# A change to a kernel

A Trainium2 kernel in raw Bass. Each change is traced through the code before it is run; then its result is given, and at the end why.

## The inputs

From the reference program:

~~~python
D_MODEL = 1024
BATCH = 1
SEQ = 512
DEPTH = 2
D_BRANCH = 512
M_HEADS = 4
M_HEAD_DIM = D_BRANCH // M_HEADS
M_CHUNK = 64
M_CONV = 4
R_BLOCKS = 8
R_BLOCK_DIM = D_BRANCH // R_BLOCKS
R_CONV = 4
R_C = 8.0
A_HEADS = 8
A_HEAD_DIM = D_BRANCH // A_HEADS
IDX_HEADS = 8
IDX_DIM = 64
TOPK_MAX = 256
Q_BLOCK = 128
ROPE_THETA = 10000.0
D_FF = 3 * D_MODEL
FFN_CONV = 3
EPS = 1e-6
IN_SPLITS = (
    2 * D_BRANCH,
    D_BRANCH,
    D_BRANCH,
    M_HEADS,
    M_HEADS,
    D_BRANCH,
    D_BRANCH,
    D_BRANCH,
    D_BRANCH,
    D_BRANCH,
    IDX_HEADS * IDX_DIM,
    IDX_DIM,
    IDX_HEADS,
    3 * D_MODEL,
)
N_IN = sum(IN_SPLITS)
CHUNK = 64
D_RWKV = D_MODEL // 2
HEAD_SIZE = 64
N_HEADS = D_RWKV // HEAD_SIZE
D_DECAY_LORA = max(32, int(round(1.8 * D_MODEL ** 0.5 / 32)) * 32)
D_AAA_LORA = max(32, int(round(1.8 * D_MODEL ** 0.5 / 32)) * 32)
D_MV_LORA = max(32, int(round(0.7 * D_MODEL ** 0.5 / 32)) * 32)
D_POOL = D_MODEL // 2
N_MOD = 6 * D_MODEL
def setup_inputs(seed=0):
    out = dict(first_inputs(seed))
    for name, value in second_inputs(seed + 1).items():
        if name != "x":
            out[name + "_2"] = value
    return out
def setup_inputs(seed=0):
    import zlib
    import numpy as np
    out = dict(_drawn_inputs(seed))
    spreads = {}
    factors = {'mlstm_conv_b': 5.5,
     'mlstm_i_bias': 64.0,
     'mlstm_norm': 5.305,
     'rglru_b_a': 44.713,
     'rglru_b_x': 23.775,
     'ffn_conv_b': 3.239,
     'norm_final': 2.729,
     'v_down_2': 2.987,
     'mu_v_2': 7.021,
     'w_up_2': 8.0,
     'a0_2': 8.0,
     'v0_2': 64.0,
     'v_up_2': 2.956,
     'k_k_2': 15.22,
     'k_a_2': 4.192,
     'lnx_g_2': 10.987,
     'lnx_b_2': 60.595,
     'pool_scale_2': 9.388,
     'norm_ffn': 4.118,
     'norm2_g_2': 3.491}
    for name, (base, spread) in spreads.items():
        noise = np.random.default_rng([zlib.crc32(name.encode()), seed]).standard_normal(out[name].shape)
        drawn = base * np.exp(spread * noise) if base else spread * noise
        out[name] = __import__('jax').numpy.asarray(drawn.astype(out[name].dtype))
    for name, factor in factors.items():
        out[name] = (out[name] * factor).astype(out[name].dtype)
    return out
~~~

## The kernel

This version passes the check below. Parts that the changes do not touch are left out, as marked.

~~~python
import math
from collections import namedtuple
from contextlib import ExitStack, contextmanager
import numpy as np
import concourse.bass as bass
from concourse import mybir
FP32 = mybir.dt.float32
FP32R = mybir.dt.float32r
ALU = mybir.AluOpType
ACT = mybir.ActivationFunctionType
AX = mybir.AxisListType
P = 128
# ... lines 13 to 15 left out
KD = D // P
ST = S // P
DB = 512
BT = DB // P
SLOT = 256
M_HEADS = 4
A_HEADS = 8
# ... lines 23 to 31 left out
CH = 64
# ... lines 33 to 79 left out
    def sem(self, name):
        if name not in self.sems:
            if name not in self.idle and self.made < self.MOST:
                self.idle[name] = self.ctx.enter_context(self.nc.semaphore(name))
                self.made += 1
            self.sems[name] = self.idle.pop(name if name in self.idle else next(iter(self.idle)))
        if name not in self.used and not name.startswith(self.LASTING):
            self.used.append(name)
        return self.sems[name]
# ... lines 89 to 94 left out
        last = [n for n in nums if n + 1 not in nums]
# ... lines 96 to 99 left out
        self.used = []
        self.nc.all_engine_barrier()
Parts = namedtuple("Parts", "sp pe act dve")
ParamParts = namedtuple("ParamParts", "sp pe clear dve cols_ok")
# ... lines 104 to 110 stand in the diff
        self.core = core
        self.raw = core.sb("w_raw", [P, 2, 2048])
        self.hi = core.sb("w_hi", [P, 2, 2048], FP32R)
        self.lo = core.sb("w_lo", [P, 2, 2048], FP32R)
# ... lines 115 to 121 left out
    def load(self, sp, u, parts):
        for s in (0, 1):
            if not (isinstance(u, int) and u == 0):
                sp.wait_ge(self.split[s], u)
            for n, (dst, src) in enumerate(parts[s]):
                sp.dma_start(dst, src).then_inc(self.extra[s] if n else self.loaded[s], 16)
    def round(self, act, u, s, view, n_extra):
# ... lines 129 to 131 left out
        if not (isinstance(u, int) and u == 0):
# ... lines 133 to 144 left out
class Schedule:
# ... lines 146 to 159 left out
    def hi(self, act, u, s):
        view, extra = (lambda b: b), 0
        if isinstance(u, int):
            if u == self.end:
                return
            sec = self.section(u)
            view = sec.view[s]
            if sec.dmas[s] > 1:
                extra = self.extra[sec.name][s]
        self.ring.round(act, u, s, view, extra)
    def lo(self, dve, u, s):
        view = (lambda b: b)
        if isinstance(u, int):
            if u == self.end:
                return
            view = self.section(u).view[s]
        self.ring.rest(dve, u, s, view)
    def load(self, sp, names, more=True):
        at = [s.name for s in self.sections].index(names[0])
        secs = self.sections[at:at + len(names)]
        after = self.sections[at + len(names):at + len(names) + 1] if more else []
        for n, sec in enumerate(secs):
            if n:
                self.load_pair(sp, sec, 0)
            if sec.pairs == 2:
                self.load_pair(sp, sec, 1)
            elif sec.pairs > 2:
                with sp.Fori(1, sec.pairs) as i:
                    self.load_pair(sp, sec, i)
        for sec in after:
            self.load_pair(sp, sec, 0)
# ... lines 191 to 195 left out
class Kernel:
# ... lines 197 to 206 left out
        self.core = core = Core(nc, ctx)
        self.ring = Ring(core)
        self.x = core.sb("x", [P, KD, S])
        self.hi = core.sb("act_hi", [P, KD, S], FP32R)
        self.lo = core.sb("act_lo", [P, KD, S], FP32R)
# ... lines 212 to 214 left out
        flat = core.sb("arena", [P, 52 * S + 16])
        self.arena = flat[:, 0:52 * S].rearrange("p (a n) -> p a n", n=S)
        self.values = flat[:, 48 * S:52 * S + 16].rearrange("p (j h n) -> p j h n", j=4, h=4)
# ... lines 218 to 220 left out
        self.ps = ctx.enter_context(nc.psum_tensor("banks", [P, 8, S], FP32))
    def use(self, schedule):
        self.schedule = schedule
        self.u0 = {name[len(self.tag):]: u for name, u in schedule.u0.items() if name.startswith(self.tag)}
    def load(self, sp, names, more=True):
        self.schedule.load(sp, [self.tag + name for name in names], more)
# ... lines 227 to 241 left out
        nc, core, ps = self.nc, self.core, self.ps
# ... lines 243 to 272 left out
    def pe_feature(self, pe, u, spent=None, between=None, done=0, order=range(KD), ready=None):
        ring, hi, lo = self.ring, self.hi, self.lo
        for s in (0, 1):
# ... lines 276 to 278 left out
            for t in (0, 1):
# ... lines 280 to 284 left out
                for at, k in enumerate(order):
# ... lines 286 to 290 left out
                    if spent is not None and b == 3 and at in (1, 3):
                        last.then_inc(spent, 1)
# ... lines 293 to 296 left out
        ring, hi, lo = self.ring, self.hi, self.lo
# ... lines 298 to 306 left out
        ring, hi, lo = self.ring, self.hi, self.lo
# ... lines 308 to 323 left out
    def norm_sems(self, tag):
        sem = self.core.sem
        return NormSems(sem(tag + "x_added"), sem(tag + "squared"), sem(tag + "pair_added"), sem(tag + "summed"),
                        sem(tag + "mean"), sem(tag + "root"), sem(tag + "rstd"), sem(tag + "spread"),
                        sem(tag + "normed"), sem(tag + "act_hi"), sem(tag + "act_lo"))
    def sq(self, i):
        return self.arena[:, self.SQ + i % 4, :]
    def square_act(self, act, n, i, m, pairs=True):
        if i >= 4:
            if pairs:
                act.wait_ge(n.pair, i - 3)
# ... lines 335 to 339 left out
    def six_dve(self, dve, n, j):
        def add(to, other):
            self.nc.vector.tensor_tensor(self.sq(to), self.sq(to), self.sq(other), ALU.add).then_inc(n.pair, 1)
# ... lines 343 to 345 left out
        elif j in (1, 3):
# ... lines 347 to 363 left out
    def spread_pe(self, pe, n, rstd, bank, wait=True):
# ... lines 365 to 386 left out
    def normalise_act(self, act, n, shift=None):
        for k in range(KD):
            act.wait_ge(n.normed, k + 1)
# ... lines 390 to 395 left out
    def normalise_dve(self, dve, n, gain, shift=None):
# ... lines 397 to 408 left out
        for k in range(KD):
            if k >= 2:
                dve.drain()
            nc.vector.scalar_tensor_tensor(tmp[k % 2], x[:, k, :], gain(k), rstd, ALU.mult, ALU.mult)\
                .then_inc(n.normed, 1)
# ... lines 414 to 417 left out
        ring, nc, hi, lo = self.ring, self.nc, self.hi, self.lo
# ... lines 419 to 439 left out
    def pe_first_plain(self, pe, u, n, order, sums, spread):
        ring, nc, hi, lo = self.ring, self.nc, self.hi, self.lo
        for s in (0, 1):
# ... lines 443 to 445 left out
            for at, k in enumerate(order):
                if s == 0:
                    pe.wait_ge(n.hi, at + 1)
                for t in (0, 1):
                    b, cols = 2 * s + t, slice(t * P, t * P + P)
                    if at == 0:
                        pe.wait_ge(n.x, order.index(b) + 1)
# ... lines 453 to 462 left out
                if s == 1 and at == 0:
                    sums(pe)
                if s == 1 and at == 2:
                    spread(pe)
    def pe_second_plain(self, pe, u, order, spent):
        ring, hi, lo = self.ring, self.hi, self.lo
        for s in (0, 1):
# ... lines 470 to 475 left out
            for at, t in steps:
                b, k, cols = 2 * s + t, order[at], slice(t * P, t * P + P)
# ... lines 478 to 483 left out
                elif s == 1 and t == 1:
                    last.then_inc(spent, 1)
    def tiles(self, a, n):
        return self.arena[:, a:a + n, :]
# ... lines 488 to 494 stand in the diff
        y_hi, y_lo, tile_ok = sem("branch_hi"), sem("branch_lo"), sem("branch_tile")
        first_made = first_bank is not None
        half_lo = sem("branch_half_lo") if first_made else None
        merged, used = sem("merged"), sem("branch_bank_free")
        acc = A[:, acc_at:acc_at + KD, :]
        prod = [A[:, prod_at, :], A[:, prod_at + 1, :]]
        n_br = len(srcs)
        def act_part(act):
            for b in range(n_br):
                if b == 2:
                    act.wait_ge(ring.done[1], u + 1)
                dst = self.hi[:, 4 * (b % 2):4 * (b % 2) + 4, :]
                if b or not first_made:
                    nc.scalar.activation(dst, self.tiles(srcs[b], 4), ACT.Copy).then_inc(y_hi, 1)
# ... lines 509 to 520 stand in the diff
                    pe.wait_ge(y_lo, b + 1 - first_made)
                else:
                    pe.wait_ge(half_lo, 2)
                for s in (0, 1):
# ... lines 525 to 527 left out
                    for t in range(4):
# ... lines 529 to 531 left out
                        elif first_made:
                            if m < 4:
                                pe.wait_ge(ring.bank_free[m], u)
                            else:
                                first_bank(pe, m)
# ... lines 537 to 543 left out
        def dve_part(dve):
            def lo_of(b):
                dve.wait_ge(y_hi, b + 1 - first_made)
                hl = slice(4 * (b % 2), 4 * (b % 2) + 4)
                nc.vector.tensor_tensor(self.lo[:, hl, :], self.tiles(srcs[b], 4),
                                        self.hi[:, hl, :].bitcast(FP32), ALU.subtract).then_inc(y_lo, 1)
# ... lines 550 to 552 left out
            for b in range(n_br):
                for m in range(KD):
# ... lines 555 to 564 left out
                    else:
# ... lines 566 to 568 left out
                        if b == n_br - 1:
                            i.then_inc(merged, 1)
# ... lines 571 to 576 left out
            for m in range(4):
                dve.sem_inc(ring.bank_free[m], n_br)
        def bank_ready(pe, m):
            pe.wait_ge(used, 8 * (n_br - 1) + m + 1)
# ... lines 581 to 583 left out
class Outer:
    def __init__(self, k, tag, name, pairs, source, base=0, gate=None, first=2, cut=False):
        self.cut, self.tag = cut, tag
        self.k, self.pairs, self.source, self.base, self.gate, self.first = k, pairs, source, base, gate, first
# ... lines 588 to 591 left out
        self.order = [4, 5, 6, 7, 0, 1, 2, 3]
        self.first_order = range(KD)
# ... lines 594 to 603 left out
    def hi(self, act, i, s):
        self.k.nc.scalar.activation(self.k.hi[:, self.at(i, s), :], self.source(i, s), ACT.Copy).then_inc(self.hi_ok, 1)
    def lo(self, dve, i, s):
        k = self.k
        dve.wait_ge(self.hi_ok, i * 2 + (s + 1))
        k.nc.vector.tensor_tensor(k.lo[:, self.at(i, s), :], self.source(i, s), k.hi[:, self.at(i, s), :].bitcast(FP32),
                                  ALU.subtract).then_inc(self.lo_ok, 1)
# ... lines 611 to 649 left out
        last = self.pairs - 1
# ... lines 651 to 709 left out
    def norm(self, gain, shift=None, both=False):
        k, n, last_u = self.k, self.n, self.u0 + self.pairs
        def pe_part(pe):
# ... lines 713 to 715 left out
            pe.wait_ge(n.pair, 5)
# ... lines 717 to 749 left out
    def plain(self, gain, conditions):
        k, n, last_u = self.k, self.n, self.u0 + self.pairs
        root_wide, root_ok = k.arena[:, k.KI, :], k.core.sem(self.tag + "root_wide")
        def pe_part(pe):
            self.pe(pe, lambda i: None)
        def sums(pe):
            pe.wait_ge(n.pair, 7)
            k.sum_slot(pe, n, 0, True, True).then_inc(n.summed, 1)
# ... lines 758 to 764 stand in the diff
                act.wait_ge(n.x, i + 1)
                if i == KD - 2:
                    act.wait_ge(k.ring.done[1], last_u)
# ... lines 768 to 775 left out
        def dve_part(dve):
            def lo_of(i):
                m = self.order[i]
# ... lines 779 to 781 left out
            conditions.add(dve, 0)
            self.slot_dve(dve, 1, 0)
            conditions.add(dve, 1)
# ... lines 785 to 801 left out
    def norm_twice(self, nxt):
        k, n, last_u = self.k, self.n, self.u0 + self.pairs
        ps, nc = k.ps, k.nc
        r1, r12 = (k.token_cols(j) for j in (0, 1))
        roots = k.arena[:, k.RSTD, 0:2 * ST]
        def sums(pe, i):
            pe.wait_ge(n.squared, i + 1)
            k.sum_columns(pe, n, k.sq(i), nxt.sum_cols[:, self.order[i], :], i == 0, i == KD - 1).then_inc(n.summed, 1)
# ... lines 810 to 854 left out
class First(Kernel):
    AQ, AK, AV, QI, KI, SC, YB, T = 0, 4, 8, 12, 16, 17, 21, 25
    conv_tiles = {'mconv': 8, 'rconv': 4}
    YA, YC = QI, AQ
    MQ, MK, MO, RX, RG, MV, GATES, HID = 28, 32, 36, 40, 44, 48, 28, 28
# ... lines 860 to 930 left out
        A, w, best = self.arena, (qt + 1) * P, self.small[:, 0:8]
# ... lines 932 to 941 left out
    def branch_inputs(self, n, rope_dram, small_dram, before, after=None, raw=None):
        nc, core, ring, ps, A = self.nc, self.core, self.ring, self.ps, self.arena
        u, sem, pad = self.u0, core.sem, self.pad
# ... lines 945 to 983 left out
        cent, sq_ok, var_ok, std_ok, y_ok, yt, yt_used = (sem("centred"), sem("squared"), sem("var"), sem("std"),
# ... lines 985 to 1079 left out
        def turn_pe(pe, h):
            pe.wait_ge(y_ok, h + 1)
            if h < 2:
                pe.wait_ge(rl_ok, 8)
            elif h == 3:
                pe.wait_ge(yt_used, 2)
            for tt in range(ST):
                last = nc.tensor.transpose(ps[:, turn_bank[h], tt * P:tt * P + P], num[:, h * ST + tt, :],
                                           self.c("ident"))
            last.then_inc(yt, 1)
# ... lines 1090 to 1092 left out
        def late_turns_dve(dve):
            for h in (3, 2):
                dve.wait_ge(yt, h + 1)
# ... lines 1096 to 1206 left out
        def act_part(act):
# ... lines 1208 to 1305 left out
            for h in (0, 1):
                act.wait_ge(yt, h + 1)
# ... lines 1308 to 1313 left out
            for b in range(4):
                self.wait_tile(act, u["av"], 3)
                nc.scalar.activation(A[:, self.AV + b, :], ps[:, b, :], ACT.Copy).then_inc(ring.bank_free[b], 1)
# ... lines 1317 to 1466 left out
        def dve_part(dve):
# ... lines 1468 to 1567 left out
            for h in range(M_HEADS):
                y = A[:, self.MQ + h, :].rearrange("p (t d) -> p t d", t=ST)
                tt_(y, y, stat[:, 4 * h:4 * h + 4].unsqueeze(2).to_broadcast([P, ST, P]), ALU.mult)
                dve.drain()
                tt_(y, y, A[:, self.MO:self.MO + 4, h * P:h * P + P], ALU.mult).then_inc(y_ok, 1)
# ... lines 1573 to 1575 left out
            nc.vector.tensor_copy(A[:, self.SC, 0:P], self.c("causal_neg"))
            dve.drain()
        return Parts(sp_part, pe_part, act_part, dve_part)
    def gates_attention(self):
# ... lines 1580 to 1588 stand in the diff
        total = self.small[:, 66:98]
        SC = 64 ** -0.5
        order = [3, 2, 1, 0]
        gates_ok = sem("gates_ok")
        heads_pe, heads_dve, heads_used, heads_left = self.late_turns
        keys_ok, heads_turned = sem("turned_used"), sem("m_y_t")
        gate_out, spent, half_hi, half_lo = sem("gate_out"), sem("gate_spent"), sem("branch_half_hi"), sem("branch_half_lo")
        LEAD, HEAD_STEPS, TILE_STEPS = 4, 5, 6 * KD
        def gate_steps(pe, first, count):
            for q in range(first, first + count):
# ... lines 1599 to 1609 left out
                elif i == 5 and b == 3 and k in (1, 3):
                    last.then_inc(spent, 1)
# ... lines 1612 to 1625 left out
        def score_pe(pe, n0, p):
            qt, c = order[n0], n0 * A_HEADS + 2 * p
            n = (qt + 1) * P
            if c:
                pe.wait_ge(biased, c)
            for h in (2 * p, 2 * p + 1):
# ... lines 1632 to 1641 stand in the diff
            qt = order[n0]
            for h in range(A_HEADS):
                c = n0 * A_HEADS + h
                if h % 2 and h < A_HEADS - 1:
                    score_pe(pe, n0, (h + 1) // 2)
                pe.wait_ge(p_sum, c + 1)
                if h:
                    pe.wait_ge(pt_ok, c)
                elif n0:
                    pe.wait_ge(yt_ok, n0)
                else:
                    pe.wait_ge(heads_left, 1)
                for j in range(qt + 1):
                    last = nc.tensor.transpose(ps[:, 5, j * P:j * P + P], prob[c % 2][:, j * P:j * P + P],
# ... lines 1656 to 1681 stand in the diff
            for h in range(A_HEADS):
                c = n0 * A_HEADS + h
                act.wait_ge(negmax, c + 1)
                nc.scalar.activation(prob[c % 2][:, 0:n], prob[c % 2][:, 0:n], ACT.Exp, bias=mx[:, c % 2:c % 2 + 1],
# ... lines 1686 to 1692 stand in the diff
                for i, s in slots_done(made(n0, h - 1) if h else made(n0 - 1, A_HEADS) if n0 else 0, made(n0, h)):
                    self.schedule.hi(act, u + i + 1, s)
            a, b = made(n0 - 1, A_HEADS - 1) if n0 else 0, made(n0, A_HEADS - 1) if n0 < 3 else 24
            def sigmoid():
                act.wait_ge(gate_out, b)
                gates = self.tiles(self.GATES + a, b - a)
# ... lines 1699 to 1701 left out
            for i, s in slots_done(made(n0, A_HEADS - 1), made(n0, A_HEADS)):
                self.schedule.hi(act, u + i + 1, s)
            if n0 == 3:
                act.wait_ge(heads_used, 2)
                act.wait_ge(heads_left, 2)
                for s in (0, 1):
                    act.wait_ge(spent, s + 1)
                    nc.scalar.activation(self.hi[:, 2 * s:2 * s + 2, :], self.tiles(self.YA + 2 * s, 2), ACT.Copy)\
                        .then_inc(half_hi, 1)
                for i, s in slots_done(made(n0, A_HEADS), 24):
                    self.schedule.hi(act, u + i + 1, s)
                sigmoid().then_inc(gates_ok, 1)
        def max_dve(dve, n0, h):
            qt, c = order[n0], n0 * A_HEADS + h
            n = (qt + 1) * P
            dve.wait_ge(att, c + 1)
            if c >= 2:
                dve.wait_ge(p_t, c - 1)
            nc.vector.tensor_tensor(prob[c % 2][:, 0:n], ps[:, 4 + 3 * (h % 2), 0:n], A[:, self.SC + qt, 0:n],
                                    ALU.add).then_inc(biased, 1)
# ... lines 1722 to 1724 left out
            nc.vector.tensor_scalar(mx[:, c % 2:c % 2 + 1], mx[:, c % 2:c % 2 + 1], -SC, None, ALU.mult)                .then_inc(negmax, 1)
# ... lines 1726 to 1729 left out
        def att_dve(dve, n0):
            qt = order[n0]
            behind = [made(n0 - 1, A_HEADS - 1), made(n0 - 1, A_HEADS)] if n0 else [0, 0]
            marks = behind + [made(n0, h) for h in range(A_HEADS)]
# ... lines 1734 to 1736 left out
            for h in range(1, A_HEADS):
                max_dve(dve, n0, h)
                if n0 == 0 and h == 2:
                    self.schedule.lo(dve, u, 1)
                if n0 == 0 and h > 1:
                    self.top_rounds(dve, 1, 2 * h, 2 * h + 2)
                    dve.drain()
# ... lines 1744 to 1756 stand in the diff
            if n0 == 3:
                for s in (0, 1):
                    dve.wait_ge(half_hi, s + 1)
                    nc.vector.tensor_tensor(self.lo[:, 2 * s:2 * s + 2, :], self.tiles(self.YA + 2 * s, 2),
# ... lines 1761 to 1767 stand in the diff
        def sp_part(sp):
            self.load(sp, ["gates"])
        def pe_part(pe):
# ... lines 1771 to 1782 left out
                att_dve(dve, n0)
        return Parts(sp_part, pe_part, act_part, dve_part)
    def conditions(self, ada):
# ... lines 1786 to 1804 stand in the diff
                ins = nc.vector.scalar_tensor_tensor(acc, ada_w[:, k, :], c_act[:, k:k + 1], acc, ALU.mult, ALU.add)
            ins.then_inc(ada_used, 1)
            dve.drain()
            nc.vector.transpose(turned, acc)
# ... lines 1809 to 1821 stand in the diff
        pad_ok, conv_ok, gelu_ok = sem("up_pad_ok"), sem("up_conv_ok"), sem("gelu_ok")
        spent = sem("act_spent")
        pad = self.pad
# ... lines 1825 to 1827 left out
        LAST = 11
        def pe_part(pe):
            def between():
                params.pe(pe)
            self.pe_first_plain(pe, u, n, order, add_up, spread)
            self.pe_second_plain(pe, u + 1, order, spent)
            self.pe_feature(pe, u + 2, order=order, ready=n.lo)
            with pe.Fori(3, LAST) as i:
                self.pe_feature(pe, i + u, order=order)
            self.pe_feature(pe, u + LAST, spent, between, order=order)
        def fold(pe):
            pe.wait_ge(mod_sums, 1)
            columns = sums.rearrange("p (c r) -> p r c", r=4)
# ... lines 1841 to 1846 left out
        def gelu(act, i):
            for t in (0, 1):
                act.wait_ge(conv_ok, i * 2 + (t + 1))
# ... lines 1850 to 1856 stand in the diff
                act.wait_ge(n.normed, at + 1)
                if at < KD - 1:
                    act.wait_ge(spent, at + 1)
                else:
                    act.wait_ge(ring.done[1], u + 2)
# ... lines 1862 to 1871 stand in the diff
                        .then_inc(ring.bank_free[t], 1)
# ... lines 1873 to 1885 stand in the diff
                nc.vector.memset(pad[b][:, 0:3], 0.0)
            def rooted_pads(i):
                for t in (0, 1):
# ... lines 1889 to 1891 left out
            def rooted_values(i):
                for t in (0, 1):
                    self.wait_tile(dve, u + i, 2 + t)
                    nc.vector.tensor_tensor(A[:, self.HID + 2 * i + t, :], ps[:, 2 + t, :], root_wide, ALU.mult)\
                        .then_inc(ring.bank_free[2 + t], 1)
            def gated(i):
                for t in (0, 1):
                    dve.wait_ge(gelu_ok, 2 * i + t + 1)
                    dst = A[:, self.HID + 2 * i + t, :]
                    nc.vector.tensor_tensor(dst, dst, g[t], ALU.mult)
            def normalised():
                for at, m in enumerate(order):
                    nc.vector.scalar_tensor_tensor(normed[at], self.x[:, m, :], gain(m), root_wide, ALU.mult, ALU.mult)\
                        .then_inc(n.normed, 1)
            def lower(first, end):
                for at in range(first, end):
                    dve.wait_ge(n.hi, KD + at + 1)
                    nc.vector.tensor_tensor(self.lo[:, at, :], normed[at], self.hi[:, at, :].bitcast(FP32), ALU.subtract)\
                        .then_inc(n.lo, 1)
            def conv(i):
                for t in (0, 1):
                    dve.drain()
                    if not isinstance(i, int) or i > 1:
# ... lines 1915 to 1923 left out
            def product(i, t):
                dve.wait_ge(gelu_ok, i * 2 + (t + 1))
                self.wait_tile(dve, i + u, 2 + t)
                dst = A[:, bass.ds(i * 2 + (self.HID + t), 1), :].rearrange("p a n -> p (a n)")
                nc.vector.tensor_tensor(dst, ps[:, 2 + t, :], g[t], ALU.mult).then_inc(ring.bank_free[2 + t], 1)
# ... lines 1929 to 1939 left out
            conv(1)
            lower(4, KD)
            rooted_values(1)
# ... lines 1943 to 1962 stand in the diff
            params.dve(dve)
            self.schedule.lo(dve, u + LAST + 1, 1)
        def bank_ready(pe, m):
            if m < 4:
                pe.wait_ge(ring.bank_free[m], u + LAST + 1)
            elif m == 4:
                pe.wait_ge(mod_ok, 1)
            elif m == 5:
# ... lines 1971 to 1977 stand in the diff
        out = Outer(self, "o_", "w_out", 2, lambda i, s: self.tiles(8 + 4 * i + 2 * s, 2), base=4)
        def first_bank(pe, m):
# ... lines 1980 to 1991 stand in the diff
        self.down = Outer(self, "d_", "down", 6, hidden, cut=True)
        params = nxt.params()
        up = self.ffn_up(late, conditions, mod_at, params, self.down)
        early = self.down.early()
        def sp_part(sp):
            attention.sp(sp)
            self.load(sp, ["branch", "w_out"])
            params.sp(sp)
            self.load(sp, ["up", "down"], more=False)
        def pe_part(pe):
            attention.pe(pe)
            merge.pe(pe)
# ... lines 2004 to 2006 left out
        def act_part(act):
            attention.act(act)
            merge.act(act)
# ... lines 2010 to 2012 left out
        def dve_part(dve):
            attention.dve(dve)
            params.clear(dve)
            dve.sem_inc(self.core.sem("ada_used"), 1)
            merge.dve(dve)
# ... lines 2018 to 2021 left out
    def back_inputs(self, nxt, rope_scratch, small_dram):
        down = self.down
        down.settle()
        norm = down.norm(lambda k: nxt.col("norm_mix", k), both=True)
        inputs = nxt.branch_inputs(down.n, rope_scratch, small_dram, lambda sp: sp.wait_ge(down.lo_ok, down.slots))
        return joined(Parts(lambda sp: nxt.load_first(sp, "misc"), *norm[1:]), inputs)
    def back_scan(self, nxt, pool_w, lora_w, v_first):
        down = self.down
# ... lines 2030 to 2032 left out
        return joined(Parts(lambda sp: nxt.load_first(sp, "lora"), *norm[1:]),
                      nxt.inputs(down.n, pool_w, lora_w, lambda sp: sp.wait_ge(x_final, 1), final_x),
                      nxt.prepare(v_first), nxt.scan())
class Second(Kernel):
    R, K, V, B, KK, G, GG, YB = 0, 4, 8, 12, 16, 20, 24, 28
# ... lines 2038 to 2041 left out
    HID = 28
# ... lines 2043 to 2110 left out
    def inputs(self, n, pool_w, lora_w, x_final, final_x=None):
        nc, core, ring, ps, A = self.nc, self.core, self.ring, self.ps, self.arena
        u = self.u0
        sem = core.sem
# ... lines 2115 to 2143 left out
        def sp_part(sp):
# ... lines 2145 to 2157 left out
            sp.dma_start(self.kept_pool, self.tiles(self.YB, 4)).then_inc(pool_kept, 16)
# ... lines 2159 to 2275 left out
    def prepare(self, v_first):
        nc, core, ring, ps, A = self.nc, self.core, self.ring, self.ps, self.arena
        u = self.u0["gates_b"]
        sem = core.sem
# ... lines 2280 to 2289 left out
        T = [A[:, self.TMP + j, :] for j in range(4)]
# ... lines 2291 to 2295 left out
        def sp_part(sp):
            if self.l == 0:
                sp.wait_ge(shift_ok, 17)
                sp.dma_start(v_first, self.tiles(self.V, 4)).then_inc(vf_in, 16)
            else:
                sp.dma_start(self.tiles(self.VF, 4), v_first).then_inc(vf_in, 16)
# ... lines 2302 to 2463 left out
    def scan(self):
        nc, core, ps, A = self.nc, self.core, self.ps, self.arena
        sem = core.sem
# ... lines 2467 to 2480 left out
        last_gates = self.u0["gates_a"] + 1
        TURNS = [(src, dst, g) for src, dst in ((self.K, self.KB_TM), (self.B, self.BB_TM)) for g in range(4)]
        w_ps, w_ok, x_ps, x_ok = sem("w_ps"), sem("w_ok"), sem("x_ps"), sem("x_ok")
        r_ps, r_ok, u_ps, u_ok, y_ps, s_ps, s_ok, y_used = (sem("rhs_ps"), sem("rhs_ok"), sem("u_ps"), sem("u_ok"),
# ... lines 2485 to 2488 left out
        LEVELS = (2, 4, 8, 16, 32)
# ... lines 2490 to 2492 left out
        LAST = len(LEVELS) - 1
# ... lines 2494 to 2497 left out
        def pe_part(pe):
# ... lines 2499 to 2581 left out
            def turn(n):
                src, _, g = TURNS[n]
                pe.wait_ge(tm_used, n + 3)
                self.turn_tokens(src, g, 4 + n % 2).then_inc(tm_turned, 1)
# ... lines 2586 to 2588 left out
            for g in range(-1, 3):
# ... lines 2590 to 2595 left out
                for n in range(LAST + 1):
# ... lines 2597 to 2610 left out
                    elif n == 2:
                        for pr in (2, 3):
                            last = output(g, 0, pr)
                        last.then_inc(y_ps, 1)
# ... lines 2615 to 2645 left out
                if g >= 0:
# ... lines 2647 to 2649 left out
                    last.then_inc(y_ps, 1)
            pe.wait_ge(self.ring.split[0], last_gates + 1)
            gate = self.pe_feature_steps(last_gates, 0)
# ... lines 2653 to 2667 left out
            last.then_inc(y_ps, 1)
# ... lines 2669 to 2681 left out
            last.then_inc(y_ps, 1)
# ... lines 2683 to 2685 left out
        def act_part(act):
# ... lines 2687 to 2691 left out
            def keep_output(g, cc):
                act.wait_ge(y_ps, 2 * g + cc + 1)
# ... lines 2694 to 2718 left out
        def dve_part(dve):
# ... lines 2720 to 2746 left out
            def next_state(c):
# ... lines 2748 to 2751 left out
                tt_(as3(new), as3(new), egl[:, :, c:c + 1].to_broadcast([P, NP, CH]), ALU.mult).then_inc(s_ok, 1)
            units = lambda v, n: v.rearrange("p (u a b) -> p u a b", u=NP, b=2 * LEVELS[n])
            def w_mask(k, n, cc):
# ... lines 2755 to 2757 left out
                product = as3(ps[:, w_bank[cc], 0:256])[:, :, 0:CH // 2].rearrange("p u (a b) -> p u a b", b=LEVELS[n])
                dve.wait_ge(w_ps, 10 * k + 2 * n + cc + 1)
                tt_(out, product, level, ALU.mult).then_inc(w_ok, 1)
# ... lines 2761 to 2765 left out
            def turn(cc):
                nc.vector.transpose(XX[cc][:, 0:256], XX[cc][:, 256:512]).then_inc(xt_ok, 1)
# ... lines 2768 to 2772 left out
            for g in range(-1, 3):
# ... lines 2774 to 2802 left out
                for cc in (0, 1):
                    dve.wait_ge(x_ps, 10 * k + 2 * LAST + cc + 1)
                    tt_(half(inverse, cc), XX[cc][:, 0:256], ps[:, w_bank[cc], 256:512], ALU.subtract).then_inc(final, 1)
            dve.wait_ge(y_ps, 6)
# ... lines 2807 to 2810 left out
    def mixed(self):
        nc, core, ring, ps, A = self.nc, self.core, self.ring, self.ps, self.arena
        u = self.u0["gates_a"] + 1
        sem = core.sem
        cent, sq_ok, var_ok, root, y_ok, yt, y_out = (sem("centred"), sem("sq_tm"), sem("var"), sem("std"),
                                                      sem("y_tm"), sem("y_t"), sem("y_affine"))
        spent, half_hi, half_lo, pool_in = sem("gate_spent"), sem("branch_half_hi"), sem("branch_half_lo"), sem("pool_in")
# ... lines 2818 to 2822 left out
        def sp_part(sp):
            sp.wait_ge(keys_read, NCH)
            sp.wait_ge(sem("pool_kept"), 16)
            sp.dma_start(self.tiles(self.KK, 4), self.kept_pool).then_inc(pool_in, 16)
        def pe_part(pe):
            pe.wait_ge(y_read, NCH)
            self.pe_feature(pe, u, spent, done=1)
            pe.wait_ge(y_ok, 1)
            for pr in range(NP):
# ... lines 2832 to 2838 left out
                last.then_inc(yt, 1)
# ... lines 2840 to 2842 left out
        def act_part(act):
# ... lines 2844 to 2852 left out
            for s in (0, 1):
                act.wait_ge(spent, s + 1)
# ... lines 2855 to 2858 left out
            for pr in range(NP):
                act.wait_ge(yt, pr + 1)
# ... lines 2861 to 2863 left out
        def dve_part(dve):
# ... lines 2865 to 2878 left out
            tt_(y, y, wide(stat), ALU.mult).then_inc(y_ok, 1)
# ... lines 2880 to 2893 left out
    def gate_up(self, n, params, down):
        nc, core, ring, ps, A = self.nc, self.core, self.ring, self.ps, self.arena
        u = self.u0["gu"]
        silu_ok, used, spent = core.sem("silu_ok"), core.sem("silu_used"), core.sem("act_spent")
        g = [A[:, 0, :], A[:, 1, :]]
        LAST = 10
# ... lines 2900 to 2904 left out
        def act_part(act):
            def turn(i):
                for t in (0, 1):
                    self.wait_tile(act, i + u, t)
                    act.wait_ge(used, i * 2 + (t + 1))
                    nc.scalar.activation(g[t], ps[:, t, :], ACT.Silu).then_inc(silu_ok, 1)
                self.schedule.hi(act, i + (u + 1), 0)
# ... lines 2912 to 2915 left out
            for s in (0, 1):
                act.wait_ge(spent, s + 1)
                down.hi(act, 0, s)
            self.schedule.hi(act, u + LAST + 1, 1)
        def dve_part(dve):
            dve.sem_inc(used, 2)
            def product(i, t):
                self.wait_tile(dve, i + u, 2 + t)
                dve.wait_ge(silu_ok, i * 2 + (t + 1))
                dst = A[:, bass.ds(i * 2 + (self.HID + t), 1), :].rearrange("p a n -> p (a n)")
                nc.vector.tensor_tensor(dst, ps[:, 2 + t, :], g[t], ALU.mult).then_inc(used, 1)
                dve.sem_inc(ring.bank_free[t], 1)
                dve.drain().then_inc(ring.bank_free[2 + t], 1)
# ... lines 2929 to 2941 left out
        def bank_ready(pe, m):
            if m < 4:
                pe.wait_ge(ring.bank_free[m], u + LAST + 1)
            elif m == 5 and params:
                pe.wait_ge(params.cols_ok, 1)
        down.bank_ready = bank_ready
        return Parts(None, pe_part, act_part, dve_part)
    def output(self, down, out):
        nc, core, ps, A = self.nc, self.core, self.ps, self.arena
        sem = core.sem
# ... lines 2952 to 2958 left out
        down.order = list(range(KD))
        down.n = down.n._replace(x=x_ok)
# ... lines 2961 to 2966 left out
        def turn(pe, m, ts):
            for t in ts:
                last = nc.tensor.transpose(ps[:, m // 4 * 4 + t, m % 4 * P:m % 4 * P + P],
                                           self.x[:, m, t * P:t * P + P], self.c("ident"))
            return last
# ... lines 2972 to 3034 left out
    def front(self, nxt, out_dram=None):
        out = Outer(self, "o_", "w_out", 2, lambda i, s: self.tiles(8 + 4 * i + 2 * s, 2),
                    gate=lambda m: self.mod[:, 16 + m:17 + m])
        mixed = self.mixed()
        merge = self.merge([self.KK, self.R], lambda b, m: self.gate_tile(8 * b + m), 8, 44, out,
                           first_bank=lambda pe, m: pe.wait_ge(self.core.sem("y_affine"), m - 3))
        out.bank_ready = merge.bank_ready
# ... lines 3042 to 3048 left out
        self.down = Outer(self, "e_" if nxt else "last_", "down_first", 6, hidden, first=1, gate=lambda m: self.mod[:, 40 + m:41 + m],
                          cut=nxt is not None)
        params = nxt.params() if nxt else None
        up = self.gate_up(out.n, params, self.down)
        after = self.down.early() if nxt else self.output(self.down, out_dram)
# ... lines 3054 to 3086 left out
    def back_scan(self, nxt, pool_w, lora_w, v_first):
        down = self.down
        down.settle()
        norm = down.norm(nxt.gain1, nxt.shift1, both=True)
        return joined(Parts(lambda sp: nxt.load_first(sp, "lora"), *norm[1:]),
                      nxt.inputs(down.n, pool_w, lora_w, lambda sp: sp.wait_ge(down.n.lo, KD)),
# ... lines 3093 to 3158 left out
        schedule = Schedule(f[0].ring, sections)
# ... lines 3160 to 3170 left out
        core = f[0].core
# ... lines 3172 to 3182 left out
    nc, core, ps, A = k.nc, k.core, k.ps, k.arena
# ... lines 3184 to 3363 left out
~~~

## The check

Each version is built for the chip and then run in the instruction-level simulator with its race detector on. The run must end, and the outputs must be finite and agree with the reference within bounds. A version can fail by a data race, a semaphore race, a deadlock, NaN or inf, wrong values, a read of memory that it has not written, or a refusal by the build. The simulator fills memory that was never written with NaN and refuses most reads of bytes that still belong to an earlier tile. The race detector takes semaphore waits and drains, with what follows from them, as order. Queue order serves between TensorE's matmuls and transposes, except in the row-tile case below; on another engine it does not order a compute instruction's write after an earlier compute instruction's read, whatever the distance. It also counts as data races, when nothing orders them, two engines on one PSUM bank and 32-partition quadrant, reads included; two matmuls from different row tiles of one tiling mode into one bank and quadrant; and two Pool instructions in which different Q7 cores both read or both write the same 16 partitions, the cores being counted from each operand's start partition. A wait on an engine's compute instruction covers its earlier compute instructions. Most reads of SBUF or PSUM bytes last written under another tensor's name are refused, padding included.

## Change 1, to the kernel above

~~~diff
--- before.py
+++ after.py
@@ -104,7 +104,7 @@
 RawParts = namedtuple("RawParts", "pe act dve")
 MergeParts = namedtuple("MergeParts", "pe act dve bank_ready first_done")
 PlainParts = namedtuple("PlainParts", "n gain order sums spread root_wide root_ok")
-Conditions = namedtuple("Conditions", "first_loads load add sums")
+Conditions = namedtuple("Conditions", "load add sums")
 NormSems = namedtuple("NormSems", "x squared pair summed mean root rstd spread normed hi lo")
 class Ring:
     def __init__(self, core):
@@ -488,7 +488,7 @@
     def wait_tile(self, eng, u, b):
         s, t = divmod(b, 2)
         eng.wait_ge((self.ring.done if t else self.ring.tile)[s], u + 1)
-    def merge(self, srcs, gate, acc_at, prod_at, out, first_bank=None, last_gates=None):
+    def merge(self, srcs, gate, acc_at, prod_at, out, first_bank=None, last_gates=None, conditions=None):
         nc, core, ring, ps, A = self.nc, self.core, self.ring, self.ps, self.arena
         u = self.u0["branch"]
         sem = core.sem
@@ -509,12 +509,18 @@
                 if b:
                     for s in (0, 1):
                         self.schedule.hi(act, u + b, s)
+            if conditions is not None:
+                act.wait_ge(y_lo, n_br - first_made)
+                conditions.load(act, 0)
             self.schedule.hi(act, u + n_br, 0)
             for s in (0, 1):
                 act.wait_ge(merged, 2 * s + 2)
                 act.wait_ge(ring.done[1], u + n_br - 1)
                 out.hi(act, 0, s)
             self.schedule.hi(act, u + n_br, 1)
+            if conditions is not None:
+                act.wait_ge(core.sem("ada_in"), 16)
+                conditions.load(act, 1)
         def pe_part(pe):
             for b in range(n_br):
                 if b or not first_made:
@@ -758,7 +764,6 @@
         def spread(pe):
             k.spread_pe(pe, n, k.token_cols(0), 6)
         def act_part(act):
-            conditions.first_loads(act)
             self.act(act)
             k.schedule.hi(act, last_u, 0)
             for i, m in enumerate(self.order):
@@ -1580,9 +1585,9 @@
         nc, core, ring, ps, A = self.nc, self.core, self.ring, self.ps, self.arena
         u = self.u0["gates"]
         sem = core.sem
-        att, biased, negmax, p_sum, p_t, pt_ok, pt_used, y_ps, y_ok, yt, yt_ok = (
+        att, biased, negmax, p_sum, p_t, pt_ok, pt_used, y_left, y_ok, yt, yt_ok = (
             sem("att"), sem("att_biased"), sem("neg_max"), sem("probs"), sem("probs_t"), sem("probs_t_ok"),
-            sem("pv_done"), sem("y_ps"), sem("y_tm"), sem("y_t"), sem("y_t_used"))
+            sem("pv_done"), sem("y_left"), sem("y_tm"), sem("y_t"), sem("y_t_used"))
         prob = [A[:, self.T, :], A[:, self.T + 1, :]]
         prob_t = [A[:, self.T + 2, :], A[:, self.KI, :]]
         mx = self.small[:, 64:66]
@@ -1632,10 +1637,10 @@
                 r = slice(64 * (h % 2), 64 * (h % 2) + 64)
                 nc.tensor.matmul(ps[:, 4 + 3 * (h % 2), 0:n], A[r, self.AQ + h // 2, qt * P:qt * P + P],
                                  A[r, self.AK + h // 2, 0:n], start=True, stop=True).then_inc(att, 1)
-        def turn_pe(pe, n0):
+        def shares_pe(pe, n0):
             pe.wait_ge(y_ok, n0 + 1)
-            for j in range(BT):
-                last = nc.tensor.transpose(ps[:, 5, j * P:j * P + P], A[:, self.SC + order[n0], j * P:j * P + P],
+            for p in range(BT):
+                last = nc.tensor.transpose(ps[:, 5, p * P:p * P + P], A[:, self.SC + order[n0], p * P:p * P + P],
                                            self.c("ident"))
             last.then_inc(yt, 1)
         def att_pe(pe, n0):
@@ -1656,26 +1661,39 @@
                                                self.c("ident"))
                 last.then_inc(p_t, 1)
                 gate_steps(pe, steps(n0, h), HEAD_STEPS)
+                if h % 2 == 0:
+                    continue
                 pe.wait_ge(pt_ok, c + 1)
-                if c == 0:
+                if h > 1:
+                    pass
+                elif n0:
+                    pe.wait_ge(y_left, n0)
+                else:
                     pe.wait_ge(heads_left, 2)
+                out = ps[:, 6, (h // 2) * P:(h // 2) * P + P]
                 for j in range(qt + 1):
-                    last = nc.tensor.matmul(ps[:, 6, h * 64:h * 64 + 64], prob_t[c % 2][:, j * P:j * P + P],
-                                            A[:, self.AV + j, h * 64:h * 64 + 64], start=(j == 0),
-                                            stop=(j == qt))
+                    for e in (0, 1):
+                        values = A[:, self.AV + j, (h - 1 + e) * 64:(h + e) * 64]
+                        last = nc.tensor.matmul(out[64 * e:64 * e + 64, :], values, prob_t[e][:, j * P:j * P + P],
+                                                start=(j == 0), stop=(j == qt))
                 last.then_inc(pt_used, 1)
             tail = steps(n0, A_HEADS)
             if n0 < 3:
                 score_pe(pe, n0 + 1, 0)
             gate_steps(pe, tail, 4)
-            turn_pe(pe, n0)
+            shares_pe(pe, n0)
             if n0 < 3:
                 gate_steps(pe, tail + 4, 4)
-        def turn_dve(dve, n0):
+        def outputs_dve(dve, n0):
             qt = order[n0]
+            tiles = lambda v: v.rearrange("p (j t) -> p j t", j=BT)
             dve.wait_ge(yt, n0 + 1)
-            nc.vector.tensor_copy(A[:, self.YC:self.YC + 4, qt * P:qt * P + P],
-                                  ps[:, 5, :].rearrange("p (j t) -> p j t", j=BT)).then_inc(yt_ok, 1)
+            dve.wait_ge(pt_used, (n0 + 1) * BT)
+            nc.vector.tensor_copy(A[:, self.YC:self.YC + 4, qt * P:qt * P + P], tiles(ps[:, 6, :])).then_inc(y_left, 1)
+            dve.drain()
+            nc.vector.tensor_tensor(A[:, self.YC:self.YC + 4, qt * P:qt * P + P],
+                                    A[:, self.YC:self.YC + 4, qt * P:qt * P + P], tiles(ps[:, 5, :]), ALU.mult)\
+                .then_inc(yt_ok, 1)
         def att_act(act, n0):
             qt = order[n0]
             n = (qt + 1) * P
@@ -1686,7 +1704,7 @@
                                      scale=SC, accum_out=total[:, c:c + 1]).then_inc(p_sum, 1)
                 act.wait_ge(p_t, c + 1)
                 if c >= 2:
-                    act.wait_ge(pt_used, c - 1)
+                    act.wait_ge(pt_used, c // 2)
                 nc.scalar.activation(prob_t[c % 2][:, 0:n], ps[:, 5, 0:n], ACT.Copy).then_inc(pt_ok, 1)
                 if c == 0:
                     self.schedule.hi(act, u, 1)
@@ -1744,13 +1762,12 @@
                 copies(dve, marks[h], marks[h + 1], marks[h - 1], marks[h])
             copies(dve, marks[A_HEADS], marks[A_HEADS + 1], marks[A_HEADS - 1], marks[A_HEADS + 1])
             a, b = made(n0, A_HEADS - 1), made(n0, A_HEADS)
-            dve.wait_ge(pt_used, n0 * A_HEADS + A_HEADS)
+            dve.wait_ge(p_sum, (n0 + 1) * A_HEADS)
             tot = total[:, n0 * A_HEADS:(n0 + 1) * A_HEADS]
             nc.vector.reciprocal(tot, tot)
             dve.drain()
-            nc.vector.tensor_tensor(A[:, self.SC + qt, :].rearrange("p (h d) -> p h d", h=A_HEADS),
-                                    ps[:, 6, :].rearrange("p (h d) -> p h d", h=A_HEADS),
-                                    tot.unsqueeze(2).to_broadcast([P, A_HEADS, 64]), ALU.mult).then_inc(y_ok, 1)
+            nc.vector.tensor_copy(A[:, self.SC + qt, :].rearrange("p (h d) -> p h d", h=A_HEADS),
+                                  tot.unsqueeze(2).to_broadcast([P, A_HEADS, 64])).then_inc(y_ok, 1)
             if n0 < 3:
                 max_dve(dve, n0 + 1, 0)
             gate_copies(dve, a, b)
@@ -1761,7 +1778,7 @@
                                             self.hi[:, 2 * s:2 * s + 2, :].bitcast(FP32), ALU.subtract)\
                         .then_inc(half_lo, 1)
                 gate_copies(dve, b, 24)
-            turn_dve(dve, n0)
+            outputs_dve(dve, n0)
             if n0 == 3:
                 for i, s in slots_done(a, 24):
                     self.schedule.lo(dve, u + i + 1, s)
@@ -1786,19 +1803,18 @@
         nc = self.nc
         adav = ada.rearrange("(k p) n -> p k n", p=P)
         acc, turned, sums = self.arena[:, 20, :], self.arena[:, 19, :], self.arena[:, 24, 0:192]
-        ada_in, ada_used, merged = self.core.sem("ada_in"), self.core.sem("ada_used"), self.core.sem("merged")
+        ada_in, ada_used = self.core.sem("ada_in"), self.core.sem("ada_used")
         c_act = self.small[:, 184:192]
         def place(i):
-            return self.tiles(self.HID if isinstance(i, int) and i == 1 else 0, KD)
+            return self.tiles({1: self.HID, 11: 8}.get(i, 0) if isinstance(i, int) else 0, KD)
         def load(act, i):
             act.dma_start(place(i), adav[:, :, bass.ds(i * 512, 512)]).then_inc(ada_in, 16)
-        def first_loads(act):
-            act.wait_ge(merged, KD)
-            for i in (0, 1):
-                load(act, i)
         def add(dve, i):
             ada_w = place(i)
-            dve.wait_ge(ada_in, 32 if isinstance(i, int) and i == 0 else i * 16 + 16)
+            if not isinstance(i, int):
+                dve.wait_ge(ada_in, i * 16 + 32)
+            elif i < 11:
+                dve.wait_ge(ada_in, i * 16 + (16 if i < 3 else 32))
             nc.vector.tensor_scalar(acc, ada_w[:, 0, :], c_act[:, 0:1], None, ALU.mult)
             for k in range(1, KD):
                 dve.drain()
@@ -1809,13 +1825,13 @@
             dve.drain()
             return nc.vector.tensor_reduce(sums[:, bass.ds(i * 16, 16)], turned.rearrange("p (b q) -> p b q", q=32),
                                            AX.X, ALU.add)
-        return Conditions(first_loads, load, add, sums)
+        return Conditions(load, add, sums)
     def ffn_up(self, late, conditions, mod_at, params, down):
         n, gain, order, add_up, spread, root_wide, root_ok = late
         sums, condition = conditions.sums, conditions.add
         ada_used, mod_ps, mod_ok, mod_sums = (self.core.sem("ada_used"), self.core.sem("mod_ps"),
                                               self.core.sem("mod_ok"), self.core.sem("mod_sums"))
-        normed = [self.arena[:, a, :] for a in (8, 9, 10, 11, 12, 13, 15, 18)]
+        normed = [self.arena[:, a, :] for a in range(8, 16)]
         nc, core, ring, ps, A = self.nc, self.core, self.ring, self.ps, self.arena
         u = self.u0["up"]
         sem = core.sem
@@ -1850,7 +1866,12 @@
                 nc.scalar.activation(g[t], g[t], ACT.Gelu_apprx_tanh).then_inc(gelu_ok, 1)
                 if isinstance(i, int) and i == 0 and t == 0:
                     self.schedule.hi(act, u + 1, 1)
+                elif isinstance(i, int) and i == LAST:
+                    act.wait_ge(spent, t + KD)
+                    down.hi(act, 0, t)
         def act_part(act):
+            act.wait_ge(ada_used, 3)
+            conditions.load(act, 2)
             gelu(act, 0)
             self.schedule.hi(act, u + 2, 0)
             for at in range(KD):
@@ -1862,10 +1883,14 @@
                 nc.scalar.activation(self.hi[:, at, :], normed[at], ACT.Copy).then_inc(n.hi, 1)
             self.schedule.hi(act, u + 2, 1)
             gelu(act, 1)
+            act.wait_ge(n.lo, 2 * KD)
+            act.wait_ge(self.core.sem("ada_in"), 48)
+            conditions.load(act, LAST)
             act.sem_inc(pad_ok, 4)
-            def turn(i):
-                act.wait_ge(ada_used, i + 1)
-                conditions.load(act, i)
+            def turn(i, more=True):
+                if more:
+                    act.wait_ge(ada_used, i + 1)
+                    conditions.load(act, i)
                 for t in (0, 1):
                     self.wait_tile(act, i + u, t)
                     nc.scalar.activation(pad[t][:, 3:3 + S], ps[:, t, :], ACT.Copy)\
@@ -1873,13 +1898,12 @@
                     act.drain().then_inc(pad_ok, 1)
                 self.schedule.hi(act, i + (u + 1), 0)
                 gelu(act, i)
-            with act.Fori(2, LAST) as i:
+            turn(2, False)
+            self.schedule.hi(act, u + 3, 1)
+            with act.Fori(3, LAST) as i:
                 turn(i)
                 self.schedule.hi(act, i + (u + 1), 1)
-            turn(LAST)
-            for s in (0, 1):
-                act.wait_ge(spent, s + KD)
-                down.hi(act, 0, s)
+            turn(LAST, False)
             self.schedule.hi(act, u + LAST + 1, 1)
         def dve_part(dve):
             for b in (0, 1):
@@ -1943,20 +1967,24 @@
             self.schedule.lo(dve, u + 2, 1)
             dve.drain()
             gated(1)
-            with dve.Fori(2, LAST) as i:
+            def pair(i):
                 conv(i)
                 self.schedule.lo(dve, i + (u + 1), 0)
                 condition(dve, i)
                 for t in (0, 1):
                     product(i, t)
                 self.schedule.lo(dve, i + (u + 1), 1)
+            pair(2)
+            with dve.Fori(3, LAST - 1) as i:
+                pair(i)
+            pair(LAST - 1)
             condition(dve, LAST).then_inc(mod_sums, 1)
+            self.schedule.lo(dve, u + LAST + 1, 0)
             conv(LAST)
-            self.schedule.lo(dve, u + LAST + 1, 0)
-            product(LAST, 0)
-            for s in (0, 1):
-                down.lo(dve, 0, s)
-            product(LAST, 1)
+            down.lo(dve, 0, 0)
+            for t in (0, 1):
+                product(LAST, t)
+            down.lo(dve, 0, 1)
             dve.wait_ge(mod_ps, 1)
             nc.vector.tensor_copy(mod_at, ps[:, 4, 0:48]).then_inc(mod_ok, 1)
             dve.drain()
@@ -1971,7 +1999,7 @@
                 pe.wait_ge(params.cols_ok, 1)
             elif m == 6:
                 fold(pe)
-        down.bank_ready, down.first_order = bank_ready, (0, 1, 2, 3, 6, 7, 4, 5)
+        down.bank_ready, down.first_order = bank_ready, (0, 1, 6, 7, 2, 3, 4, 5)
         return Parts(None, pe_part, act_part, dve_part)
     def front(self, nxt, ada, mod_at):
         A = self.arena
@@ -1980,12 +2008,13 @@
             if m == 5:
                 pe.wait_ge(self.core.sem("y_t_used"), 4)
             elif m == 6:
-                pe.wait_ge(self.core.sem("y_tm"), 4)
+                pe.wait_ge(self.core.sem("y_left"), 4)
+        conditions = self.conditions(ada)
         attention = self.gates_attention()
         merge = self.merge([self.YA, self.YB, self.YC], lambda b, m: A[:, self.GATES + 8 * b + m, :], 8, self.T, out,
-                           first_bank=first_bank, last_gates=lambda dve: dve.wait_ge(self.core.sem("gates_ok"), 1))
+                           first_bank=first_bank, last_gates=lambda dve: dve.wait_ge(self.core.sem("gates_ok"), 1),
+                           conditions=conditions)
         out.bank_ready = merge.bank_ready
-        conditions = self.conditions(ada)
         n1, late = out.plain(lambda k: self.col("norm_ffn", k), conditions)
         def hidden(i, s):
             return A[:, bass.ds(i * 4 + (self.HID + 2 * s), 2), :]
~~~

### Trace

1. Hunks in order.
- `Conditions` loses `first_loads`.
- `merge` gains `conditions`. ACT issues load 0 (tiles 0-7) after `y_lo`, and load 1 (tiles `HID`=28-35) after `out.hi` and `ada_in` 16.
- `plain` drops `first_loads`, and with it `merged` ≥ KD.
- Attention renames `y_ps` to `y_left`. PV is now transposed and per head pair into bank 6. Reciprocal shares go through tile SC+qt and bank 5. `outputs_dve` writes YC.
- `pt_used` now counts pairs, and the wait before the reciprocal moves to `p_sum`.
- `conditions`: place(11) is tiles 8-15, with new `ada_in` thresholds. `normed` becomes tiles 8..15.
- `ffn_up`: ACT and DVE loops are peeled, down's hi/lo move, and `first_order` changes.
- `front` waits on `y_left` for bank 6.

2. PV shapes. For h=1, `values` is AV columns 0:64 (e=0) and 64:128 (e=1), each [128,64]. The moving operand is `prob_t[e]` [128,128] and the output is partitions 0-63 or 64-127, 128 fp32 columns at (h//2)*128. The bank is 512 wide and h=7 ends at 512. c=n0*8+h, so even heads sit in `prob_t[0]` and odd heads in `prob_t[1]`, matching e.

3. Do the interleaved `start` flags of e=0 and e=1 clear each other? The Trainium skill's PSUM page makes the clear cover one bank times the quadrants written. e=0 owns quadrants 0-1 and e=1 owns 2-3. A later pair's start clears bits of finished columns only, not data. K is 128 rows in both, so there are no differing row tiles.

4. `prob_t` reuse. ACT waits `pt_used` ≥ c//2. For c=2 and c=3 that is 1, the end of pair (0,1). For c=8 it is 4, all pairs of n0=0. For c=31 it is 15, pair (28,29), which last read `prob_t[1]`. Can PE stall? At even h it does not wait for PV. At h odd it waits `pt_ok` c+1, and ACT needs only `p_t` c+1, already incremented. No cycle.

5. Bank 6 reuse. The first write for n0=0 comes at h=1 after `heads_left` 2. For n0≥1 it waits `y_left` ≥ n0, incremented by the copy out of bank 6, which itself waited `pt_used` (n0+1)*4. Merge waits `y_left` 4 for m=6. Bank 5: shares come after `pt_ok` of c=8n0+7; the next h=0 transpose waits `yt_ok` n0, the multiply's increment. Bank conflicts are closed.

6. Values. Tile SC+qt holds 1/total at (h,d). Transposing block p puts head 2p in partitions 0-63 and 2p+1 in 64-127, by token, exactly bank 6's layout. The in-place multiply reads YC after `dve.drain()`. It has one PSUM input.

7. Is `p_sum` enough before `reciprocal(tot)`? ACT's accumulators are complete at (n0+1)*8. Tile SC+qt was last read by `max_dve` on the same engine, and the drain after `reciprocal` orders the overwrite. YC columns qt overlay AQ columns qt, whose scores already passed through `att`. `KI` is 16 and `SC` starts at 17, so `prob_t[1]` is disjoint.

8. Load 0. Tiles 0-7 hold YC and AK. ACT waits `y_lo` 2 (n_br=3, first_made). `y_hi` counts b=1 and b=2, and `lo_of(2)` is the second `y_lo`, so both readers of YC are finished. AK's last PE read is covered through `att` and DVE. Does waiting there block DVE? `lo_of(2)` needs `y_hi` 2, already issued.

9. Load 1 overwrites gates 28-35, the b=0 gates. ACT has passed `merged` 4, an increment from the b=2 pass, later than every b=0 product on DVE. Closed.

10. The removed `merged` ≥ KD also preceded `self.act`, which casts tiles 12-15 for pair 1. Who waits for merges m=4..7 now? `Outer.hi` has no wait. Outer's ACT body and the end of merge's DVE body are left out. The original wait served the DMA over tiles still in use, and the Second block uses the same merge and Outer with no `first_loads`, which suggests an order of their own, but no printed line proves it. This stays as a risk.

11. `ada_in` counts. Loads 0, 1, 2 give 16, 32, 48. Load 11 comes after ACT's wait for 48 and gives 64, and load i (3..10) gives 16i+32. DVE waits 16, 32, 48 for i=0..2, 80 for i=3, 16i+32 inside the loop, and 192 for i=10. Loads 11 and 3 may be in flight together, but 80 needs both in full, and load 4 waits `ada_used` 5. i=11 has no wait; add(10)'s 192 is the sum of all twelve loads.

12. `ada_used` starts at 1; add 0 and add 1 make 3, so load 2 may overwrite tiles 0-7. Load 3 waits 4, i.e. add(2). Loops: DVE runs 2, 3..9, 10, 11; ACT runs 2, 3..10, 11. No pair is lost.

13. Load 11 over `normed` waits `n.lo` 16. `lower` waits `n.hi` KD+at+1, in keeping with a first round of eight; DVE reaches `lower(4, KD)` without a later ACT step. Are tiles 14 and 17 special, since the old list skipped them? Tile 17 stays skipped, and 14 is new. Tile 16 is `root_wide`. As `out`'s source, 14 is finished before. Where `g`, `RSTD` and `SQ` lie is left out, so tile 14 is not fully closed.

14. Tail. In `gelu(LAST)` ACT waits `spent` 8 and 9, and PE increments those at b==3, needing from DVE nothing later than `pair(10)`. DVE's `schedule.lo(u+12, 0)` needs ACT's hi of that slot, issued before `gelu(LAST)`. `down.lo(0,0)` needs `down.hi` t=0, which follows conv(11) on DVE. `product(11,t)` follows with `gelu_ok` waits. No cycle.

15. `first_order` moves m=6 ahead of 2 and 3. `fold` waits `mod_sums`, incremented by condition(11) before conv(11). m=4 still follows fold, so `mod_ps` precedes the `mod_ok` wait. m=2 and m=3 wait for products that do not depend on PE's m=6. Outer's use of the order is left out.

16. Weighing: no printed line fails. The riskiest new access is load 11 into tiles 8-15, closed by `act.wait_ge(n.lo, 2 * KD)` and DVE's wait of 192. What remains open is the dropped `merged` wait and tile 14; either would show as a data race. The forecast is a pass.

Verdict before the run: it passes the check (chance of passing: 72 in 100).

### Result

The version passed the check. It also gave the right result on a Trainium2 chip.

## Why change 1 passed

A near version failed with a semaphore race:

~~~text
SemaphoreRace: DVE (I-6683) waits for semaphore $219 ada_in >= 48, which can be met by Activation (I-4921) (incremented it to 48) and also by Activation (I-4964) (incremented it to 64): on hardware the wait may pass after either.
~~~

From that version to this one:

~~~diff
--- before.py
+++ after.py
@@ -1885,4 +1885,5 @@
             gelu(act, 1)
             act.wait_ge(n.lo, 2 * KD)
+            act.wait_ge(self.core.sem("ada_in"), 48)
             conditions.load(act, LAST)
             act.sem_inc(pad_ok, 4)
~~~

Load 11 was moved early, into tiles 8-15, so two loads can follow each other before DVE has passed its wait for load 2. `conditions.load(act, 2)` raises `ada_in` from 32 to 48, and `conditions.load(act, LAST)` raises it from 48 to 64. `condition(dve, 2)` waits for 48.

In the near version only `act.wait_ge(n.lo, 2 * KD)` stood before load 11. That wait orders the reuse of the `normed` tiles but says nothing of load 2's arrival. The message names the result: the wait for 48 can be met by I-4921 (to 48) or by I-4964 (to 64).

The Trainium skill's DMA page states the rule. A DMA's increment of 16 comes from engines that finish independently, so two DMAs in flight on one semaphore can fill a count before the first has landed.

`act.wait_ge(self.core.sem("ada_in"), 48)` makes ACT issue load 11 only after load 2 is complete. Loads 11 and 3 may still overlap, but the next DVE wait is 80 = 5 x 16, which needs both in full. No wait asks for 64. Load 1 is kept behind load 0 in the same way, by the `ada_in` 16 wait in `merge`.

The trace in hindsight. The forecast was right. Step 11 decided it: it places load 11 "after ACT's wait for 48" and checks 80 and 192. It did not ask what else could meet DVE's 48 without that wait, and step 16 credits `n.lo` and 192 rather than this line.

Step 4 is false in "ACT needs only `p_t` c+1": from c = 2 ACT also waits `pt_used` ≥ c//2. At odd c that is (c-1)/2 pairs, all issued earlier, so there is still no cycle.

Step 10 leaned on left-out Outer code and a likeness to the Second block. Steps 13, 14 and 15 also rest partly on left-out lines. The pass settles the dropped `merged` wait and tile 14 for the race detector; the chip run shows only a right result.

To carry over. When a DMA on a shared semaphore is issued earlier, list every wait that its increment could also satisfy, and check that the DMA is ordered after that wait, that the issuing engine first waits for the previous load's full count, or that the next wait's count needs both loads.
